# A change to a kernel

A Trainium2 kernel in Tile. Each change is traced through the code before it is run; then its result is given, and at the end why.

## The inputs

From the reference program:

~~~python
D_MODEL = 2048
BATCH = 1
SEQ = 512
DEPTH = 2
GRID_W = 64
CTX_LEN = 256
HEAD_DIM = 128
HALF_DIM = HEAD_DIM // 2
AXIS_FREQS = HEAD_DIM // 4
ROPE_THETA = 10000.0
N_HEADS_A = 8
N_KV_A = 2
N_HEADS_B = 8
N_KV_B = 2
G_A = N_HEADS_A // N_KV_A
G_B = N_HEADS_B // N_KV_B
Q_BLOCK = 128
WINDOW = 128
BAND = Q_BLOCK + 2 * WINDOW
ATTN_SCALE = HEAD_DIM ** -0.5
NEG_INF = -1e30
Q_W = (N_HEADS_A + N_HEADS_B) * HEAD_DIM
KV_A_W = N_KV_A * HEAD_DIM
KV_B_W = N_KV_B * HEAD_DIM
KV_W = 2 * KV_A_W + 2 * KV_B_W
ATTN_WIDTH = Q_W
EVEN_IN = Q_W + KV_W + ATTN_WIDTH
POOL_WIDTH = D_MODEL
POOL_SIZES = (2, 4, 8, 16)
N_POOL_GROUPS = len(POOL_SIZES)
POOL_GROUP = POOL_WIDTH // N_POOL_GROUPS
ODD_IN = 2 * POOL_WIDTH
EPS = 1e-6
N_EVEN = (DEPTH + 1) // 2
N_ODD = DEPTH // 2
DEPTH_2 = 1
SB_HEADS = D_MODEL // (2 * HEAD_DIM)
RET_HEADS = D_MODEL // (2 * HEAD_DIM)
SB_WIDTH = SB_HEADS * HEAD_DIM
RET_WIDTH = RET_HEADS * HEAD_DIM
MIX_WIDTH = SB_WIDTH + RET_WIDTH
RET_CHUNK = 128
def setup_inputs(seed=0):
    out = dict(first_inputs(seed))
    for name, value in second_inputs(seed + 1).items():
        if name != "x":
            out[name + "_2"] = value
    return out
def setup_inputs(seed=0):
    import zlib
    import numpy as np
    out = dict(_drawn_inputs(seed))
    spreads = {}
    factors = {'ev_pre_g': 2.772,
     'ev_post_g': 3.002,
     'ev_q_norm': 8.0,
     'ev_k_norm': 8.0,
     'ev_sink': 8.0,
     'od_post_g': 3.659,
     'norm_gain_2': 4.48,
     'sb_q_gain_2': 8.0,
     'sb_k_gain_2': 8.0,
     'ret_norm_gain_2': 8.0}
    for name, (base, spread) in spreads.items():
        noise = np.random.default_rng([zlib.crc32(name.encode()), seed]).standard_normal(out[name].shape)
        drawn = base * np.exp(spread * noise) if base else spread * noise
        out[name] = __import__('jax').numpy.asarray(drawn.astype(out[name].dtype))
    for name, factor in factors.items():
        out[name] = (out[name] * factor).astype(out[name].dtype)
    return out
~~~

## The kernel

This version passes the check below. Parts that the changes do not touch are left out, as marked.

~~~python
import heapq
from contextlib import ExitStack
import numpy as np
import concourse.bass as bass
import concourse.tile as tile
from concourse import mybir
from concourse._compat import with_exitstack
F32 = mybir.dt.float32
F32R = mybir.dt.float32r
AF = mybir.ActivationFunctionType
ALU = mybir.AluOpType
AX = mybir.AxisListType
PSUM = bass.MemoryType.PSUM
DRAM = bass.MemoryType.DRAM
D = 2048
T = 512
CT = 256
HD = 128
KT = D // 128
# ... lines 20 to 29 left out
    off = 0
# ... lines 31 to 73 left out
        self.now = 0
# ... lines 75 to 77 left out
        self.rate = 0.0
        self.credit = 0.0
    def at(self, dt, fn):
        self.n += 1
        heapq.heappush(self.q, (self.now + dt, self.n, fn))
    def tick(self):
        self.now += 1
        while self.q and self.q[0][0] <= self.now:
            heapq.heappop(self.q)[2]()
        if self.bg is not None:
            self.credit += self.rate
            while self.credit >= 1:
                self.credit -= 1
                if next(self.bg, None) is None:
                    break
# ... lines 93 to 98 left out
def kernel_body(ctx: ExitStack, tc: tile.TileContext, a):
    nc = tc.nc
    act, dve, pool_e, pe, sp = nc.scalar, nc.vector, nc.gpsimd, nc.tensor, nc.sync
    ctx.enter_context(tc.manual_schedule())
    nc.scalar.preload_act_table_set("natural_log_exp_and_others")
    gp = ctx.enter_context(tc.tile_pool(name="gp", bufs=1))
    wp = ctx.enter_context(tc.tile_pool(name="wp", bufs=3))
    lp = ctx.enter_context(tc.tile_pool(name="lp", bufs=3))
    pp = ctx.enter_context(tc.tile_pool(name="pp", bufs=1, space=PSUM))
    dp = ctx.enter_context(tc.tile_pool(name="dp", bufs=1, space=DRAM))
    g0 = pp.tile([128, 512], F32, name="g0")
    g1 = pp.tile([128, 512], F32, name="g1")
    bs = pp.tile([128, 1024], F32, name="bs")
    bt = pp.tile([128, 1024], F32, name="bt")
    bo = pp.tile([128, 512], F32, name="bo")
    bm = pp.tile([128, 512], F32, name="bm")
    S0, S1, T0, T1 = bs[:, 0:512], bs[:, 512:1024], bt[:, 0:512], bt[:, 512:1024]
    GB = [g0, g1]
    xd = dp.tile([KT, 128, T], F32, name="xd")
    yd = dp.tile([KT, 128, T], F32, name="yd")
    hhi = gp.tile([128, KT, T], F32R, name="hhi")
    hlo = [None] * KT
    vt = gp.tile([128, 384], F32, name="vt")
    cst = gp.tile([128, 706], F32, name="cst")
    ones = gp.tile([128, 128], F32, name="ones")
# ... lines 124 to 126 left out
    modv = gp.tile([128, 7, KT], F32, name="modv")
# ... lines 128 to 133 left out
    ident = cv("ident")
    tk = Ticker()
    def copy_a(out, in_):
        act.activation(out, in_, AF.Copy)
    def sub(out, x, y):
        dve.tensor_tensor(out=out, in0=x, in1=y, op=ALU.subtract)
    def add(out, x, y):
        dve.tensor_tensor(out=out, in0=x, in1=y, op=ALU.add)
    def mul(out, x, y):
        dve.tensor_tensor(out=out, in0=x, in1=y, op=ALU.mult)
    def split(src, hi, lo):
        copy_a(hi, src)
        sub(lo, src, hi)
    def mm3(out, ahi, alo, bhi, blo, start, stop):
        pe.matmul(out, lhsT=ahi, rhs=bhi, start=start, stop=False)
        pe.matmul(out, lhsT=ahi, rhs=blo, start=False, stop=False)
        pe.matmul(out, lhsT=alo, rhs=bhi, start=False, stop=stop)
    def rsqrt_mean(out, in_, n):
        act.activation(out, in_, AF.Ln, bias=eps_c, scale=1.0 / n)
        act.activation(out, out, AF.Exp, scale=-0.5)
    def silu_to(out, src, t1, t2):
        act.activation(t1, src, AF.Abs)
        act.activation(t1, t1, AF.Exp, scale=-1.0)
        act.activation(t1, t1, AF.Ln, bias=one_c)
        dve.scalar_tensor_tensor(out=t2, in0=src, scalar=0.0, in1=t1, op0=ALU.min, op1=ALU.subtract)
        act.activation(t2, t2, AF.Exp)
# ... lines 160 to 166 stand in the diff
            pcs, off = [], 0
# ... lines 168 to 216 stand in the diff
    kvw = ev_w[:, D:D + 1024]
    L1 = []
    def l1(kind, i):
        c0 = {"q": 0, "z": D + 1024, "kA": D, "vA": D + 256, "kB": D + 512, "vB": D + 768}[kind] + 128 * i
        L1.append((kind, i, c0))
# ... lines 222 to 240 left out
    spec_outer(1, [(kvw, 0, 1024)])
    for _, _, c0 in L1:
# ... lines 243 to 249 stand in the diff
    spec_wout(ev_o)
    spec_outer(1, [(od_w, 0, 512), (od_w, D, 384)])
    for j in L2:
# ... lines 253 to 255 left out
        else:
            c0 = 128 * j[1] + (D if j[0] == "z" else 0)
# ... lines 258 to 265 left out
    def kinner(bank, done):
        for c in range(2):
            hi, lo = feed.take()
# ... lines 269 to 277 left out
    def kouter(nk, width, items, pre):
        for c in range(KT // nk):
            hi, lo = feed.take()
            for kk in range(nk):
                k = c * nk + kk
                pre(k)
                for bank, off in items:
                    s = slice(kk * width + off, kk * width + off + 128)
                    mm3(bank, hi[:, s], lo[:, s], hhi[:, k, :], hlo[k], k == 0, k == KT - 1)
                tk.tick()
    st = ExitStack()
    sg = st.enter_context(tc.tile_pool(name="sg", bufs=1))
# ... lines 290 to 292 left out
    def vload(i, r, src, n, dst=None):
        sp.dma_start(out=vrow[r:r + n, i, :] if dst is None else vrow[r:r + n, i, dst[0]:dst[1]], in_=src)
    r16 = lambda v: v.rearrange("(r c) -> r c", c=128)
    vload(0, 0, r16(a["c"][0]), 16)
    vload(0, 16, r16(a["c_ctx"]), 16)
    vload(0, 32, r16(a["c_2"][0]), 16)
# ... lines 299 to 309 stand in the diff
    vload(1, 0, r16(a["od_mod_b"][0]), 48)
    vload(1, 48, r16(a["b_ada_2"][0]), 48)
# ... lines 312 to 334 left out
    def vcol(i, r, n=1):
        return vt[:, 128 * i + r:128 * i + r + n]
    csil = sg.tile([128, KT, 32], F32, name="csil")
    s1 = sg.tile([128, 48], F32, name="s1")
    s2 = sg.tile([128, 48], F32, name="s2")
    silu_to(sil, vt[:, 0:48], s1, s2)
    dve.memset(csil, 0.0)
    dve.tensor_copy(csil[:, :, 0], sil[:, 0:16])
    dve.tensor_copy(csil[:, :, 1], sil[:, 16:32])
    chi = sg.tile([128, KT, CT], F32R, name="chi")
# ... lines 345 to 384 stand in the diff
        for hf in range(2):
            s = ss.tile([128, 8, 256], F32, tag="slab", name="slab")
            for v in range(2):
                c0 = v * D + 128 * kb
                sp.dma_start(
                    out=s[:, :, 128 * v:128 * v + 128],
                    in_=modw[hf * 1024:(hf + 1) * 1024, c0:c0 + 128].rearrange("(k p) c -> p k c", p=128),
# ... lines 392 to 397 stand in the diff
    def start_gemv(kb):
        hs = slabs.pop(kb)
        for kt in range(16):
            j = kt % 4
# ... lines 402 to 410 left out
    def start_h(kb):
        ev = st2.pop(kb)
        for v in range(2):
            pe.matmul(bm[:, 256 + 2 * v:258 + 2 * v], lhsT=ev[:, 128 * v:128 * v + 128], rhs=cv("sel"), start=True, stop=True)
        ab = sg.tile([128, 4], F32, tag="ab", name="ab", bufs=2)
        dve.tensor_scalar(out=ab[:, 0:2], in0=bm[:, 256:258], scalar1=vcol(0, 48 + kb), scalar2=None, op0=ALU.add)
        dve.tensor_scalar(out=ab[:, 2:4], in0=bm[:, 258:260], scalar1=vcol(0, 64 + kb), scalar2=1.0, op0=ALU.add, op1=ALU.add)
# ... lines 418 to 424 stand in the diff
        hi, lo = feed.take()
        for bank, off in ((g0, 0), (g1, 128), (bo, 256)):
            mm3(bank, hi[:, off:off + 128], lo[:, off:off + 128], hhi[:, k, :], hlo[k], k == 0, k == 15)
# ... lines 428 to 440 stand in the diff
    MODS = {
        "ev_gate": (modw, 2 * D, 0, vcol(0, 48 + 32, 16)),
        "od_shift": (od_mw, 0, 0, vcol(1, 0, 16)),
        "od_scale": (od_mw, D, 0, vcol(1, 16, 16)),
        "od_gate": (od_mw, 2 * D, 0, vcol(1, 32, 16)),
# ... lines 446 to 449 left out
    done_mods = set()
    def mod_stream():
        jobs = [(n, ch, kt) for n in MODI for ch in range(4) for kt in range(16)]
        tiles = {}
# ... lines 454 to 532 stand in the diff
        if norm:
            s = pool.tile([128, T], F32, tag="t3", name="t3")
            act.activation(s, bank, AF.Square)
        mul(t1, bank, cos)
        mul(t2[0:64, :], bank[64:128, :], sin[0:64, :])
        mul(t2[64:128, :], bank[0:64, :], sin[64:128, :])
        if not norm:
            add(t1, t1, t2)
            finish(t1)
            return
        pool_e.tensor_tensor(out=t1, in0=t1, in1=t2, op=ALU.add)
        def later():
            pe.matmul(bm, lhsT=ones, rhs=s, start=True, stop=True)
# ... lines 546 to 552 stand in the diff
    cosg = ap.tile([128, T], F32, name="cosg")
    sing = ap.tile([128, T], F32, name="sing")
    def load_const(t, n):
        o, w = CONSTS[n]
        sp.dma_start(out=t, in_=a["consts"][:, o:o + w])
    def gain_tables(r, rs):
        load_const(cosg, "cos1")
        load_const(sing, "sin1")
        if r is not None:
# ... lines 562 to 569 stand in the diff
            ap.tile([128, T + CT], F32R, tag="khi", name="khi", bufs=2),
            ap.tile([128, T + CT], F32R, tag="klo", name="klo", bufs=2),
# ... lines 572 to 576 left out
    def k_done(h):
        def fin(t):
            if h < 2:
                split(t, kvt[h][0][:, 0:T], kvt[h][1][:, 0:T])
# ... lines 581 to 588 stand in the diff
                pe.transpose(bm[:, 128 * j:128 * j + 128], t[:, 128 * j:128 * j + 128], ident)
            b3 = bm[:, :].rearrange("p (s d) -> p s d", d=128)
            if h < 2:
# ... lines 592 to 604 stand in the diff
        for h in range(2):
            act.activation(jk[:, 0:128], ba[:, 128 * h:128 * h + 128], AF.Square, accum_out=ssk[:, 2 * t + h:2 * t + h + 1])
    rsqrt_mean(ssk, ssk, HD)
    for t in range(2):
        ba, bb = (S0, S1) if t == 0 else (T0, T1)
        kcs = tp.tile([128, 768], F32, tag="p", name="kcs")
        for h in range(4):
# ... lines 612 to 616 left out
            kc[t, h] = kt_
        for h in range(4):
            v = (ba if h < 2 else bb)[:, 256 + 128 * (h % 2):384 + 128 * (h % 2)]
            if h < 2:
# ... lines 621 to 641 stand in the diff
        t2 = pool.tile([128, T], F32, tag="t2", name="t2")
        o = pool.tile([128, T], F32, tag="zs", name="zs")
        silu_to(o, bank, t1, t2)
        zs[h] = o
    qt = {}
    def q_done(h, bank):
        def fin(t):
            qh = ap.tile([128, T], F32R, tag="qh", name="qh", bufs=2)
            ql = ap.tile([128, T], F32R, tag="ql", name="ql", bufs=2)
            split(t, qh, ql)
            qt[h] = (qh, ql)
# ... lines 653 to 657 left out
    def attn(h):
# ... lines 659 to 666 left out
        def scores(j):
# ... lines 668 to 680 left out
            sv = bs[:, n0:768]
# ... lines 682 to 697 left out
        def trans(j):
            p, n0 = pexp.pop(j)
            hf = j // 2
            if j % 2 == 0:
                pts[hf] = (
                    tp.tile([128, 6, 256], F32R, tag="pth", name="pth", bufs=1),
                    tp.tile([128, 6, 256], F32R, tag="ptl", name="ptl", bufs=1),
                )
            ph, pl = pts[hf]
            nb_ = (768 - n0) // 128
            for i in range(nb_):
                pe.transpose(bt[:, 128 * i:128 * i + 128], p[:, n0 + 128 * i:n0 + 128 * i + 128], ident)
            qs = slice(128 * (j % 2), 128 * (j % 2) + 128)
            base = blocks(j)[0] - (0 if isA else hf)
            nx = len(blocks(j))
            tv = bt[:, 0:128 * nb_].rearrange("p (s q) -> p s q", q=128)
            if isA:
                segs = [(0, 6, 0)]
            else:
                segs = [(0, nx, base), (nx, nx + 2, 3)] if base + nx != 3 else [(0, nx + 2, base)]
            for s0, s1_, d0 in segs:
                n = s1_ - s0
                split(tv[:, s0:s1_, :], ph[:, d0:d0 + n, qs], pl[:, d0:d0 + n, qs])
        def pv(hf):
            ph, pl = pts.pop(hf)
            vhi, vlo = kvt[kv][2], kvt[kv][3]
            o = bo[:, 256 * hf:256 * hf + 256]
            if isA:
                todo = [(i, i, 0, 256) for i in range(6)]
            else:
                todo = [(4, 3, 0, 256), (5, 4, 0, 256)]
                for s in range(hf, hf + 3):
                    js = [j for j in (2 * hf, 2 * hf + 1) if s in blocks(j)]
                    c0 = 128 * (js[0] - 2 * hf)
                    todo.append((s, s - hf, c0, c0 + 128 * len(js)))
            for n, (vi, sl, c0, c1) in enumerate(todo):
# ... lines 734 to 750 stand in the diff
        split(vraw[h], kvt[h][2], kvt[h][3])
    tk.rate = 1.0
    for n, (kind, i, c0) in enumerate(L1):
        def done(bank, kind=kind, i=i):
# ... lines 755 to 758 left out
            elif kind == "kB":
                rope_prep(bank, cosg, sing, tp, False, k_done(2 + i))
            else:
                v_done(i + (2 if kind == "vB" else 0), bank)
# ... lines 763 to 769 stand in the diff
        wout_kouter(banks)
        lay[0] += 1
# ... lines 772 to 774 left out
        wl = ws.enter_context(tc.tile_pool(name=f"wo{layer}", bufs=1))
        ot = wl.tile([128, KT, T], F32, name="ot") if layer < 3 else None
        xs_ = wl.tile([128, KT, T], F32, name="xs") if layer < 3 else None
        xl = {}
        accs = {}
        def load_x(m):
# ... lines 781 to 793 stand in the diff
            if layer == 1:
                t = xl.pop(m)
                b = [S0, S1][m % 2]
# ... lines 797 to 804 left out
        def evac(m, bank):
# ... lines 806 to 809 left out
            def tmp(n):
                return wl.tile([128, T], F32, tag=n if m else "a" + n, name=n, bufs=1)
# ... lines 812 to 824 left out
        def evac3(m, bank):
# ... lines 826 to 832 left out
            def later():
# ... lines 834 to 838 left out
                if m >= KT - 4:
                    sp.dma_start(out=a["out"][0, :, 128 * m:128 * m + 128].rearrange("(s p) f -> p s f", p=128),
                                 in_=ob[:, :, c:c + 128])
                elif m % 4 == 3:
                    sp.dma_start(out=a["out"][0, :, 128 * (m - 3):128 * m + 128].rearrange("(s p) f -> p s f", p=128), in_=ob)
# ... lines 844 to 850 stand in the diff
            ev(m, b)
        for m in range(3, KT):
# ... lines 853 to 867 left out
        add(t, t, T1)
        rsqrt_mean(nb_, t, D)
        sh, scn = ("od_shift", "od_scale") if layer == 1 else ("ad_shift", "ad_scale")
        def make_h(k):
# ... lines 872 to 879 stand in the diff
            if "dbg" in a:
                sp.dma_start(out=a["dbg"][3 + layer, k], in_=x_)
            mul(v, x_, nb_)
            act.activation(v, v, AF.Identity, bias=mcol(sh, k), scale=mcol(scn, k))
            split(v, hhi[:, k, :], hlo[k])
# ... lines 885 to 891 stand in the diff
    kouter7([(g0, 0), (g1, 128), (S0, 256), (S1, 384), (T0, 512), (T1, 640), (bo, 768)], mk)
    tk.drain()
    ws.close()
    st = ExitStack()
# ... lines 896 to 901 stand in the diff
        if m % 4 == 0:
            plt[g] = (ap.tile([128, 4, T], F32R, tag="plh", name="plh", bufs=2), ap.tile([128, 4, T], F32R, tag="pll", name="pll", bufs=2))
        up = tp.tile([128, T + 16], F32, tag="up", name="up")
# ... lines 905 to 907 left out
        cur = up
        lo, hi = 0, T + 16
        step = 1
        ww = 2
        while ww <= w:
# ... lines 913 to 919 left out
            cur, lo, hi = nx, lo2, hi2
# ... lines 921 to 933 left out
    def z2_done(m, bank):
        t1 = tp.tile([128, T], F32, tag="t1", name="t1")
        t2 = tp.tile([128, T], F32, tag="t2", name="t2")
        o = tp.tile([128, T], F32, tag="zs", name="zs", bufs=5)
# ... lines 938 to 944 left out
    for n, j in enumerate(L2):
        bank = GB[n % 2]
        if j[0] == "p":
            g, i = j[1], j[2]
            if i % 2 == 0:
                wcur = feed.take()
            hi, lo = (w_[:, :].rearrange("p (k c) -> p k c", c=256) for w_ in wcur)
            c = slice(128 * (i % 2), 128 * (i % 2) + 128)
            ph, pl = plt[g]
# ... lines 954 to 960 stand in the diff
        elif j[0] == "u":
            kinner(bank, lambda b, m=j[1]: u_done(m, b))
        else:
            kinner(bank, lambda b, m=j[1]: z2_done(m, b))
# ... lines 965 to 971 stand in the diff
    ap = st.enter_context(tc.tile_pool(name="ap3", bufs=1))
    tp = st.enter_context(tc.tile_pool(name="tp3", bufs=2))
# ... lines 974 to 987 left out
    zs = {}
    def qk_done(nm, h, bank):
        def fin(t):
            hi = ap.tile([128, T], F32R, tag=nm + "h", name=nm + "h", bufs=2)
            lo = ap.tile([128, T], F32R, tag=nm + "l", name=nm + "l", bufs=2)
            split(t, hi, lo)
            qk[nm, h] = (hi, lo)
# ... lines 995 to 997 left out
        s = tp.tile([128, T], F32, tag="t3", name="t3")
        act.activation(s, bank, AF.Square)
        g = gq if nm == "q" else vcol(2, 43)
        def later():
            pe.matmul(bm, lhsT=ones, rhs=s, start=True, stop=True)
            rsqrt_mean(s, bm, HD)
# ... lines 1004 to 1010 stand in the diff
        def later():
            for j in range(4):
                pe.transpose(bm[:, 128 * j:128 * j + 128], t[:, 128 * j:128 * j + 128], ident)
            b3 = bm[:, :].rearrange("p (s d) -> p s d", d=128)
            vh = ap.tile([128, 4, 128], F32R, tag="vh", name="vh", bufs=2)
            vl = ap.tile([128, 4, 128], F32R, tag="vl", name="vl", bufs=2)
            if h >= 8:
                mu = tp.tile([128, 4], F32, tag="mu", name="mu")
                vc = tp.tile([128, 4, 128], F32, tag="t2", name="t2")
                dve.reduce_sum(out=mu, in_=b3, axis=AX.X)
                dve.tensor_scalar(out=mu, in0=mu, scalar1=1.0 / HD, scalar2=None, op0=ALU.mult)
                sub(vc, b3, mu[:, :].unsqueeze(2).to_broadcast([128, 4, 128]))
# ... lines 1023 to 1029 stand in the diff
        kh, kl = qk.pop(("k", h))
        for i in range(4):
            s = slice(128 * i, 128 * i + 128)
            mm3(PS[i], kh[:, s], kl[:, s], qh[:, 128 * i:T], ql[:, 128 * i:T], True, True)
# ... lines 1034 to 1044 left out
    def sb_attn(h):
        d = {}
        def one():
# ... lines 1048 to 1060 left out
        def two():
# ... lines 1062 to 1071 left out
            for ps, c0, c1 in RNG:
                dve.tensor_tensor(out=zl[:, c0:c1], in0=zl[:, c0:c1], in1=ps, op=ALU.subtract)
                act.activation(zl[:, c0:c1], zl[:, c0:c1], AF.Exp)
            mask(zl)
            wh, wl_ = hl()
            split(zl, wh, wl_)
# ... lines 1078 to 1089 stand in the diff
            qk_scores(h)
            lg = float(np.log1p(-np.exp2(-5.0 - (h - 8))))
            dk = ap.tile([128, T], F32, tag="dk", name="dk", bufs=1)
            act.activation(dk, rel, AF.Exp, scale=lg)
# ... lines 1094 to 1100 left out
        def two():
            pv3(h, d["wh"], d["wl"])
            s = tp.tile([128, T], F32, tag="t3", name="t3")
            act.activation(s, bo, AF.Square)
            d["s"] = s
        def three():
# ... lines 1107 to 1119 stand in the diff
        elif n == "v":
# ... lines 1121 to 1136 stand in the diff
        kinner(GB[n % 2], lambda b, nm=nm, h=h: done3(nm, h, b))
    need("ad_gate")
    wout([g0, g1, T1], 3, st.close)
_INS = ["x", "c", "ctx", "c_ctx", "ev_mod_w", "ev_mod_b", "ev_pre_g", "ev_post_g", "ev_w_in", "ev_q_norm", "ev_k_norm",
# ... lines 1141 to 1158 left out
~~~

## The check

Each version is built for the chip and then run in the instruction-level simulator with its race detector on. The run must end, and the outputs must be finite and agree with the reference within bounds. A version can fail by a data race, a semaphore race, a deadlock, NaN or inf, wrong values, a read of memory that it has not written, or a refusal by the build. The simulator fills memory that was never written with NaN and refuses most reads of bytes that still belong to an earlier tile. Tile gives a tile its slot at its first write; tiles of one tag take their slots in the order in which the code first writes them, while other ready work may be reordered; a deadlock over slots is found when the kernel is built.

## Change 1, to the kernel above

~~~diff
--- before.py
+++ after.py
@@ -160,7 +160,7 @@
         mul(out, src, t2)
     specs = []
     def spec_inner(w, c0, k0, nk=8, nc_=128):
-        specs.append((nk * nc_, [(nk, nc_, 0, w[k0 * 128:(k0 + nk) * 128, c0:c0 + nc_])]))
+        specs.append((nk * nc_, [(nk, nc_, 0, w[k0 * 128:(k0 + nk) * 128, c0:c0 + nc_])], None))
     def spec_outer(nk, pieces):
         wtot = sum(n for _, _, n in pieces)
         for k0 in range(0, KT, nk):
@@ -168,49 +168,78 @@
             for w, c0, n in pieces:
                 pcs.append((nk, wtot, off, w[k0 * 128:(k0 + nk) * 128, c0:c0 + n]))
                 off += n
-            specs.append((nk * wtot, pcs))
+            specs.append((nk * wtot, pcs, None))
     class Feed:
         RAW = 4
         AHEAD = 2
         loaded = 0
-        split_n = 0
         cur = 0
         raw = {}
         tiles = {}
-        def load(self, i):
-            n, pcs = specs[i]
-            r = wp.tile([128, 1024], F32, tag="raw", name="raw", bufs=self.RAW)
-            for nk, w, off, src in pcs:
-                sp.dma_start(
-                    out=r[:, 0:nk * w].rearrange("p (k w) -> p k w", w=w)[:, :, off:off + src.shape[1]],
-                    in_=src.rearrange("(k p) c -> p k c", p=128),
-                )
-            self.raw[i] = r
+        split_done = set()
+        def load_more(self):
+            while self.loaded < len(specs):
+                i = self.loaded
+                if i >= self.RAW and i - self.RAW not in self.split_done:
+                    break
+                n, pcs, y0 = specs[i]
+                r = wp.tile([128, 1024], F32, tag="raw", name="raw", bufs=self.RAW)
+                if y0 is not None:
+                    if not (y0 in stored and y0 + 1 in stored):
+                        raise RuntimeError(f"y {y0} not stored")
+                    sp.dma_start(out=r[:, :].rearrange("p (k t) -> p k t", t=T), in_=yd[y0:y0 + 2].rearrange("k p t -> p k t"))
+                else:
+                    for nk, w, off, src in pcs:
+                        sp.dma_start(
+                            out=r[:, 0:nk * w].rearrange("p (k w) -> p k w", w=w)[:, :, off:off + src.shape[1]],
+                            in_=src.rearrange("(k p) c -> p k c", p=128),
+                        )
+                self.raw[i] = r
+                self.loaded += 1
         def do_split(self, i):
-            n = specs[i][0]
+            while i not in self.raw:
+                before = self.loaded
+                self.load_more()
+                assert self.loaded > before, i
+            n, _, y0 = specs[i]
             r = self.raw.pop(i)
-            hi = wp.tile([128, 1024], F32R, tag="whi", name="whi", bufs=self.AHEAD + 1)
-            lo = wp.tile([128, 1024], F32R, tag="wlo", name="wlo", bufs=self.AHEAD + 1)
-            split(r[:, 0:n], hi[:, 0:n], lo[:, 0:n])
-            self.tiles[i] = (hi, lo)
-        def prefetch(self):
+            if y0 is not None:
+                copy_a(hhi[:, y0:y0 + 2, :], r[:, :].rearrange("p (k t) -> p k t", t=T))
+                for j in range(2):
+                    sub(hlo[y0 + j], r[:, T * j:T * j + T], hhi[:, y0 + j, :])
+            else:
+                hi = wp.tile([128, 1024], F32R, tag="whi", name="whi", bufs=self.AHEAD + 1)
+                lo = wp.tile([128, 1024], F32R, tag="wlo", name="wlo", bufs=self.AHEAD + 1)
+                split(r[:, 0:n], hi[:, 0:n], lo[:, 0:n])
+                self.tiles[i] = (hi, lo)
+            self.split_done.add(i)
+        def prefetch(self, now):
+            n = 0
+            i = now
+            while i < len(specs) and n <= self.AHEAD:
+                if specs[i][2] is None:
+                    if i not in self.split_done:
+                        self.do_split(i)
+                    n += 1
+                i += 1
+            self.load_more()
+        def take(self):
             i = self.cur
-            lim = min(len(specs), i + self.AHEAD + 1)
-            while self.split_n < lim:
-                while self.loaded <= self.split_n:
-                    self.load(self.loaded)
-                    self.loaded += 1
-                self.do_split(self.split_n)
-                self.split_n += 1
-            while self.loaded < min(len(specs), self.split_n + self.RAW):
-                self.load(self.loaded)
-                self.loaded += 1
-        def take(self):
-            self.prefetch()
-            i = self.cur
-            self.cur += 1
+            while specs[i][2] is not None:
+                i += 1
+            self.prefetch(i)
+            self.cur = i + 1
             return self.tiles.pop(i)
+        def y_split(self, p):
+            for i in range(self.cur, len(specs)):
+                if specs[i][2] == 2 * p:
+                    self.do_split(i)
+                    return
     feed = Feed()
+    KEEP = 12
+    stored = set()
+    kept = {}
+    lay = [0]
     ev_w, od_w, w2 = a["ev_w_in"][0], a["od_w_in"][0], a["w_in_2"][0]
     ev_o, od_o, w2_o = a["ev_w_out"][0], a["od_w_out"][0], a["w_out_2"][0]
     pw = a["od_pool_w"][0]
@@ -243,7 +272,10 @@
         spec_inner(ev_w, c0, 0)
         spec_inner(ev_w, c0, 8)
     def spec_wout(w):
-        spec_outer(2, [(w, 0, 384)])
+        for p in range(KT // 2):
+            if 2 * p < KEEP:
+                specs.append((2 * T, None, 2 * p))
+            specs.append((768, [(2, 384, 0, w[p * 256:(p + 1) * 256, 0:384])], None))
         for m in range(3, KT):
             spec_inner(w, 128 * m, 0)
             spec_inner(w, 128 * m, 8)
@@ -299,11 +331,12 @@
     vload(0, 48, r16(a["ev_mod_b"][0]), 48)
     vload(0, 96, r16(a["ev_pre_g"][0]), 16)
     vload(0, 112, r16(a["ev_post_g"][0]), 16)
-    srcs = [(a["x"][0], t) for t in range(4)] + [(a["ctx"][0], t) for t in range(2)]
     def load_tok(i):
-        src, t = srcs[i]
+        src, nt = (a["x"][0], 4) if i < 4 else (a["ctx"][0], 2)
+        w = D // nt
+        c0 = w * (i if i < 4 else i - 4)
         x_t = ss.tile([128, D], F32, tag="slab", name="xtok")
-        sp.dma_start(out=x_t, in_=src[t * 128:(t + 1) * 128, :])
+        sp.dma_start(out=x_t[:, :].rearrange("p (t c) -> p t c", c=w), in_=src[:, c0:c0 + w].rearrange("(t p) c -> p t c", p=128))
         return x_t
     sp.dma_start(out=cst[:, 0:706], in_=a["consts"][:, 0:706])
     toks = {i: load_tok(i) for i in range(4)}
@@ -345,40 +378,39 @@
     clo = [None] * KT
     xn = [gp.tile([128, T], F32, tag=f"hl{k}", name=f"xn{k}") for k in range(KT)]
     cn = [sg.tile([128, CT], F32, tag=f"cl{k}", name=f"cn{k}") for k in range(KT)]
-    sq = sg.tile([128, 12], F32, name="sq")
-    rs = sg.tile([128, 6], F32, name="rs")
+    sqx = sg.tile([128, 4, 4], F32, name="sqx")
+    sqc = sg.tile([128, 2, 2], F32, name="sqc")
+    rs = sg.tile([128, 4], F32, name="rs")
     rbc = sg.tile([128, T + CT], F32, name="rbc")
-    def sums(i):
-        for hf in range(2):
-            act.activation(bs, toks[i][:, 1024 * hf:1024 * hf + 1024], AF.Square, accum_out=sq[:, 2 * i + hf:2 * i + hf + 1])
-    def bcast(i0, i1, bank, c0):
-        n = i1 - i0
-        sv = sq[:, 2 * i0:2 * i1].rearrange("p (i t) -> p i t", t=2)
-        add(rs[:, i0:i1], sv[:, :, 0], sv[:, :, 1])
-        rsqrt_mean(rs[:, i0:i1], rs[:, i0:i1], D)
+    def bcast(sq, n, bank, c0):
+        dve.reduce_sum(out=rs[:, 0:n], in_=sq, axis=AX.X)
+        rsqrt_mean(rs[:, 0:n], rs[:, 0:n], D)
         dg = sg.tile([128, 4, 128], F32, tag="dg", name="dg")
-        for i in range(i0, i1):
-            dve.tensor_scalar(out=dg[:, i - i0, :], in0=ident, scalar1=rs[:, i:i + 1], scalar2=None, op0=ALU.mult)
+        for i in range(n):
+            dve.tensor_scalar(out=dg[:, i, :], in0=ident, scalar1=rs[:, i:i + 1], scalar2=None, op0=ALU.mult)
         pe.matmul(bank[:, 0:128 * n], lhsT=ones, rhs=dg[:, 0:n, :], start=True, stop=True)
-        dve.tensor_copy(rbc[:, c0:c0 + 128 * n], bank[:, 0:128 * n])
-    for i in range(4):
-        sums(i)
-    bcast(0, 4, T0, 0)
-    tbanks = [g0, g1, bo, T1]
-    for k in range(KT):
-        b = tbanks[k % 4]
-        for i in range(4):
-            pe.transpose(b[:, 128 * i:128 * i + 128], toks[i][:, 128 * k:128 * k + 128], ident)
-        mul(xn[k], b, rbc[:, 0:T])
-    for i in (4, 5):
-        toks[i] = load_tok(i)
-        sums(i)
-    bcast(4, 6, T0, T)
-    for k in range(KT):
-        b = tbanks[k % 4]
-        for i in range(2):
-            pe.transpose(b[:, 128 * i:128 * i + 128], toks[4 + i][:, 128 * k:128 * k + 128], ident)
-        mul(cn[k], b[:, 0:CT], rbc[:, T:T + CT])
+        copy_a(rbc[:, c0:c0 + 128 * n], bank[:, 0:128 * n])
+    tbanks = [g0, g1, bo, T1, S0, S1]
+    nbk = 0
+    for i in range(6):
+        nt = 4 if i < 4 else 2
+        w = D // nt
+        x_t = toks.pop(i)
+        sq = (sqx if i < 4 else sqc)[:, :, i if i < 4 else i - 4]
+        for t in range(nt):
+            act.activation(bt[:, 0:w] if w > 512 else T0, x_t[:, w * t:w * t + w], AF.Square, accum_out=sq[:, t:t + 1])
+        for j in range(w // 128):
+            k = (w // 128) * (i if i < 4 else i - 4) + j
+            b = tbanks[nbk % 6] if i < 4 else [g0, g1, bo, S0, S1][nbk % 5]
+            nbk += 1
+            for t in range(nt):
+                pe.transpose(b[:, 128 * t:128 * t + 128], x_t[:, w * t + 128 * j:w * t + 128 * j + 128], ident)
+            dve.tensor_copy(xn[k] if i < 4 else cn[k], b[:, 0:128 * nt])
+        if i + 4 < 6:
+            toks[i + 4] = load_tok(i + 4)
+        if i == 3:
+            bcast(sqx, 4, bm, 0)
+    bcast(sqc, 2, bm, T)
     modw = a["ev_mod_w"][0]
     def load_slab(kb):
         hs = []
@@ -392,6 +424,7 @@
                 )
             hs.append(s)
         return hs
+    feed.load_more()
     slabs = {0: load_slab(0)}
     slabs[1] = load_slab(1)
     st2 = {}
@@ -418,7 +451,8 @@
         dve.tensor_scalar(out=ab[:, 2:4], in0=ab[:, 2:4], scalar1=vcol(0, 96 + kb), scalar2=None, op0=ALU.mult)
         for src, hi, lo, n, v, pl, tag in ((xn, hhi, hlo, T, 0, gp, "hl"), (cn, chi, clo, CT, 1, sg, "cl")):
             t = sg.tile([128, T], F32, tag="ht", name="ht", bufs=2)
-            act.activation(t[:, 0:n], src[kb], AF.Identity, bias=ab[:, v:v + 1], scale=ab[:, 2 + v:3 + v])
+            mul(t[:, 0:n], src[kb], rbc[:, (0 if v == 0 else T):(T if v == 0 else T + CT)])
+            act.activation(t[:, 0:n], t[:, 0:n], AF.Identity, bias=ab[:, v:v + 1], scale=ab[:, 2 + v:3 + v])
             lo[kb] = pl.tile([128, n], F32R, tag=f"{tag}{kb}", name=f"{tag}{kb}")
             split(t[:, 0:n], hi[:, kb, :], lo[kb])
     def start_mm(k):
@@ -428,13 +462,12 @@
         for bank, tt, off in ((S0, 0, 0), (S1, 0, 512), (T0, 1, 0), (T1, 1, 512)):
             s = slice(128 * tt, 128 * tt + 128)
             mm3(bank, chi[:, k, s], clo[k][:, s], hi[:, off:off + 512], lo[:, off:off + 512], k == 0, k == 15)
-    for kb in range(KT + 2):
+    for kb in range(KT + 1):
         if kb < KT:
             start_gemv(kb)
-        if kb >= 2:
-            start_mm(kb - 2)
-        if kb < KT:
             start_h(kb)
+        if kb >= 1:
+            start_mm(kb - 1)
     st.close()
     MODI = {"ev_gate": 0, "od_shift": 1, "od_scale": 2, "od_gate": 3, "ad_shift": 4, "ad_scale": 5, "ad_gate": 6}
     od_mw, ad_mw = a["od_mod_w"][0], a["w_ada_2"][0]
@@ -454,79 +487,102 @@
         def load(i):
             n, ch, kt = jobs[i]
             w, c0, _, _ = MODS[n]
-            s = lp.tile([128, 512], F32, tag="ms", name="ms", bufs=2)
+            s = lp.tile([128, 512], F32, tag="ms", name="ms", bufs=4)
             sp.dma_start(out=s, in_=w[kt * 128:(kt + 1) * 128, c0 + 512 * ch:c0 + 512 * ch + 512])
             tiles[i] = s
-        load(0)
+        def fin1(n, ch, acc):
+            for j in range(4):
+                pe.matmul(bm[32 * j:32 * j + 32, 0:128], lhsT=ones[:, 0:32], rhs=acc[:, 128 * j:128 * j + 128], start=True, stop=True)
+            me = lp.tile([128, 128], F32, tag="mev", name="mev", bufs=1)
+            dve.tensor_copy(me, bm[:, 0:128])
+            return me
+        def fin2(n, ch, me):
+            bias = MODS[n][3]
+            pe.transpose(bm[:, 128:256], me, ident)
+            add(modv[:, MODI[n], 4 * ch:4 * ch + 4], bm[:, 128:256].rearrange("p (j r) -> p j r", r=32)[:, :, 0],
+                bias[:, 4 * ch:4 * ch + 4])
+            if ch == 3:
+                mv = modv[:, MODI[n], :]
+                if n == "ev_gate":
+                    mul(mv, mv, vcol(0, 112, 16))
+                elif n == "od_gate":
+                    mul(mv, mv, vcol(1, 112, 16))
+                elif n == "od_scale":
+                    dve.scalar_tensor_tensor(out=mv, in0=mv, scalar=1.0, in1=vcol(1, 96, 16), op0=ALU.add, op1=ALU.mult)
+                elif n == "ad_scale":
+                    dve.scalar_tensor_tensor(out=mv, in0=mv, scalar=1.0, in1=vcol(2, 16, 16), op0=ALU.add, op1=ALU.mult)
+                done_mods.add(n)
+        PRE = 3
+        for i in range(PRE):
+            load(i)
+        pend = None
         for i, (n, ch, kt) in enumerate(jobs):
-            if i + 1 < len(jobs):
-                load(i + 1)
+            if i + PRE < len(jobs):
+                load(i + PRE)
             s = tiles.pop(i)
             w, c0, so, bias = MODS[n]
             sc = sil[:, so + kt:so + kt + 1]
             if kt == 0:
-                acc = lp.tile([128, 512], F32, tag="macc", name="macc", bufs=1)
+                acc = lp.tile([128, 512], F32, tag="macc", name="macc", bufs=2)
                 dve.tensor_scalar(out=acc, in0=s, scalar1=sc, scalar2=None, op0=ALU.mult)
             else:
                 dve.scalar_tensor_tensor(out=acc, in0=s, scalar=sc, in1=acc, op0=ALU.mult, op1=ALU.add)
+            if pend is not None and kt == 5:
+                pend = (pend[0], pend[1], fin1(*pend))
+            if pend is not None and kt == 8:
+                fin2(*pend)
+                pend = None
+            if kt == 15:
+                pend = (n, ch, acc)
             yield True
-            if kt == 15:
-                for j in range(4):
-                    pe.matmul(bm[32 * j:32 * j + 32, 0:128], lhsT=ones[:, 0:32], rhs=acc[:, 128 * j:128 * j + 128], start=True, stop=True)
-                me = lp.tile([128, 128], F32, tag="mev", name="mev", bufs=1)
-                dve.tensor_copy(me, bm[:, 0:128])
-                yield True
-                pe.transpose(bm[:, 128:256], me, ident)
-                add(modv[:, MODI[n], 4 * ch:4 * ch + 4], bm[:, 128:256].rearrange("p (j r) -> p j r", r=32)[:, :, 0],
-                    bias[:, 4 * ch:4 * ch + 4])
-                if ch == 3:
-                    mv = modv[:, MODI[n], :]
-                    if n == "ev_gate":
-                        mul(mv, mv, vcol(0, 112, 16))
-                    elif n == "od_gate":
-                        mul(mv, mv, vcol(1, 112, 16))
-                    elif n == "od_scale":
-                        dve.scalar_tensor_tensor(out=mv, in0=mv, scalar=1.0, in1=vcol(1, 96, 16), op0=ALU.add, op1=ALU.mult)
-                    elif n == "ad_scale":
-                        dve.scalar_tensor_tensor(out=mv, in0=mv, scalar=1.0, in1=vcol(2, 16, 16), op0=ALU.add, op1=ALU.mult)
-                    done_mods.add(n)
-                yield True
+        me = fin1(*pend)
+        yield True
+        fin2(pend[0], pend[1], me)
+        yield True
     tk.bg = mod_stream()
     def need(*names):
         while not all(n in done_mods for n in names):
             next(tk.bg)
     def mcol(n, m):
         return modv[:, MODI[n], m:m + 1]
-    stored = set()
-    lay = [0]
     def store_y(k, yt):
+        if k >= KEEP:
+            kept[k] = yt
+            return
         sp.dma_start(out=yd[k], in_=yt)
         if "dbg" in a:
             sp.dma_start(out=a["dbg"][lay[0], k], in_=yt)
         stored.add(k)
     def wout_kouter(banks):
-        yl = {}
-        def load(k):
-            assert k in stored, k
-            t = lp.tile([128, T], F32, tag="yl", name="yl", bufs=2)
-            sp.dma_start(out=t, in_=yd[k])
-            yl[k] = t
-        def sp_(k):
-            if k < KT:
-                t = yl.pop(k)
-                split(t, hhi[:, k, :], hlo[k])
-        load(0), load(1)
-        sp_(0)
-        load(2)
-        sp_(1)
-        def pre(k):
-            if k + 3 < KT:
-                load(k + 3)
-            sp_(k + 2)
         rate, tk.rate = tk.rate, 0.0
-        kouter(2, 384, [(b, 128 * i) for i, b in enumerate(banks)], pre)
+        items = [(b, 128 * i) for i, b in enumerate(banks)]
+        def ysplit(k):
+            if k >= KT:
+                return
+            if k < KEEP:
+                if k % 2 == 0:
+                    feed.y_split(k // 2)
+            else:
+                split(kept.pop(k), hhi[:, k, :], hlo[k])
+        for k in range(4):
+            ysplit(k)
+        for p in range(KT // 2):
+            hi, lo = feed.take()
+            for kk in range(2):
+                k = 2 * p + kk
+                for bank, off in items:
+                    s = slice(kk * 384 + off, kk * 384 + off + 128)
+                    mm3(bank, hi[:, s], lo[:, s], hhi[:, k, :], hlo[k], k == 0, k == KT - 1)
+                tk.tick()
+            ysplit(2 * p + 4)
+            ysplit(2 * p + 5)
         tk.rate = rate
         stored.clear()
+    ytags = [None]
+    def y_tile(k):
+        if k >= KEEP:
+            return ap.tile([128, T], F32, tag=ytags[0][k - KEEP], name="yk", bufs=1)
+        return tp.tile([128, T], F32, tag="y", name="y", bufs=1)
     def rope_prep(bank, cos, sin, pool, norm, finish):
         t1 = pool.tile([128, T], F32, tag="t1", name="t1")
         t2 = pool.tile([128, T], F32, tag="t2", name="t2")
@@ -546,7 +602,7 @@
             rsqrt_mean(s, bm, HD)
             mul(t1, t1, s)
             finish(t1)
-        tk.at(1, later)
+        tk.at(2, later)
     st = ExitStack()
     ap = st.enter_context(tc.tile_pool(name="ap", bufs=1))
     tp = st.enter_context(tc.tile_pool(name="tp", bufs=2))
@@ -562,8 +618,8 @@
             dve.tensor_scalar(out=cosg, in0=cosg, scalar1=vcol(2, r), scalar2=None, op0=ALU.mult)
             dve.tensor_scalar(out=sing, in0=sing, scalar1=vcol(2, rs), scalar2=None, op0=ALU.mult)
     gain_tables(41, 45)
-    kraw = {h: ap.tile([128, T + CT], F32, name=f"kraw{h}") for h in (2, 3)}
-    vraw = {h: ap.tile([128, 6, 128], F32, name=f"vraw{h}") for h in (2, 3)}
+    kraw = {h: ap.tile([128, T + CT], F32, tag=f"kraw{h}", name=f"kraw{h}") for h in (2, 3)}
+    vraw = {h: ap.tile([128, 6, 128], F32, tag=f"vraw{h}", name=f"vraw{h}") for h in (2, 3)}
     kvt = {}
     def kv_alloc(h):
         kvt[h] = [
@@ -581,8 +637,8 @@
             else:
                 copy_a(kraw[h][:, 0:T], t)
         return fin
-    def v_done(h, bank):
-        t = tp.tile([128, T], F32, tag="t1", name="t1")
+    def v_done(h, bank, tag="t1"):
+        t = tp.tile([128, T], F32, tag=tag, name="t1")
         copy_a(t, bank)
         def later():
             for j in range(4):
@@ -592,13 +648,12 @@
                 split(b3, kvt[h][2][:, 0:4, :], kvt[h][3][:, 0:4, :])
             else:
                 copy_a(vraw[h][:, 0:4, :], b3)
-        tk.at(1, later)
+        tk.at(2, later)
     rope_prep(g0, cosg, sing, tp, True, k_done(0))
     rope_prep(g1, cosg, sing, tp, True, k_done(1))
-    tk.tick()
-    v_done(0, bo)
+    v_done(0, bo, "zs")
     ssk = ap.tile([128, 4], F32, name="ssk")
-    jk = tp.tile([128, T], F32, tag="t3", name="jk")
+    jk = tp.tile([128, T], F32, tag="y", name="jk", bufs=1)
     kc = {}
     for t in range(2):
         ba, bb = (S0, S1) if t == 0 else (T0, T1)
@@ -621,21 +676,22 @@
                 split(v, kvt[h][2][:, 4 + t, :], kvt[h][3][:, 4 + t, :])
             else:
                 copy_a(vraw[h][:, 4 + t, :], v)
-    def ctx_k():
-        for h in range(4):
-            b = S0 if h < 2 else S1
-            for t in range(2):
-                o = 256 * (h % 2) + 128 * t
-                pe.transpose(b[:, o:o + 128], kc[t, h], ident)
-            s = b[:, 256 * (h % 2):256 * (h % 2) + 256]
-            if h < 2:
-                kg = tp.tile([128, T], F32, tag="t3", name="t3")
-                dve.tensor_scalar(out=kg[:, 0:256], in0=s, scalar1=vcol(2, 41), scalar2=None, op0=ALU.mult)
-                split(kg[:, 0:256], kvt[h][0][:, T:T + CT], kvt[h][1][:, T:T + CT])
-            else:
-                copy_a(kraw[h][:, T:T + CT], s)
-    tk.at(2, ctx_k)
-    tk.at(3, lambda: gain_tables(40, 44))
+    def ctx_k(h):
+        b = S0 if h < 2 else S1
+        for t in range(2):
+            o = 256 * (h % 2) + 128 * t
+            pe.transpose(b[:, o:o + 128], kc[t, h], ident)
+        v = b[:, 256 * (h % 2):256 * (h % 2) + 256]
+        if h < 2:
+            kg = tp.tile([128, T], F32, tag="t3", name="t3")
+            dve.tensor_scalar(out=kg[:, 0:256], in0=v, scalar1=vcol(2, 41), scalar2=None, op0=ALU.mult)
+            split(kg[:, 0:256], kvt[h][0][:, T:T + CT], kvt[h][1][:, T:T + CT])
+        else:
+            copy_a(kraw[h][:, T:T + CT], v)
+    for h in range(4):
+        tk.at(2 + h, lambda h=h: ctx_k(h))
+    tk.at(1, lambda: gain_tables(40, 44))
+    ytags[0] = ["kraw2", "vraw2", "kraw3", "vraw3"]
     zs = {}
     def z_done(h, bank, pool):
         t1 = pool.tile([128, T], F32, tag="t3", name="t3")
@@ -734,17 +790,19 @@
                 mm3_t = (o[:, c0:c1], vhi[:, vi, :], vlo[:, vi, :], ph[:, sl, c0:c1], pl[:, sl, c0:c1])
                 mm3(*mm3_t, n == 0, n == len(todo) - 1)
         def fin():
-            y = tp.tile([128, T], F32, tag="y", name="y", bufs=1)
+            y = y_tile(h)
             mul(y, bo, zs.pop(h))
             store_y(h, y)
         b0 = 3
         tk.at(b0, lambda: scores(0))
-        tk.at(b0 + 2, lambda: (scores(1), trans(0)))
-        tk.at(b0 + 4, lambda: (scores(2), trans(1)))
-        tk.at(b0 + 5, lambda: pv(0))
-        tk.at(b0 + 6, lambda: (scores(3), trans(2)))
-        tk.at(b0 + 8, lambda: trans(3))
-        tk.at(b0 + 9, lambda: (pv(1), fin()))
+        tk.at(b0 + 2, lambda: scores(1))
+        tk.at(b0 + 3, lambda: trans(0))
+        tk.at(b0 + 4, lambda: scores(2))
+        tk.at(b0 + 5, lambda: trans(1))
+        tk.at(b0 + 6, lambda: scores(3))
+        tk.at(b0 + 7, lambda: (pv(0), trans(2)))
+        tk.at(b0 + 9, lambda: trans(3))
+        tk.at(b0 + 11, lambda: (pv(1), fin()))
     def kv_switch(h):
         kv_alloc(h)
         split(kraw[h], kvt[h][0], kvt[h][1])
@@ -763,7 +821,7 @@
             if kind == "q" and i == 7:
                 tk.at(2, lambda: gain_tables(None, None))
             if kind == "kB":
-                tk.at(3, lambda: kv_switch(2 + i))
+                tk.at(6, lambda: kv_switch(2 + i))
         kinner(GB[n % 2], done)
     need("ev_gate")
     def wout(banks, layer, close):
@@ -781,13 +839,13 @@
             if m >= KT:
                 return
             if layer == 1:
-                t = lp.tile([128, 4, 128], F32, tag="yl", name="yl", bufs=2)
+                t = wl.tile([128, 4, 128], F32, tag="yl", name="yl", bufs=2)
                 sp.dma_start(out=t, in_=a["x"][0, :, 128 * m:128 * m + 128].rearrange("(s p) c -> p s c", p=128))
                 xl[m] = t
             elif layer == 2:
                 sp.dma_start(out=xs_[:, m, :], in_=xd[m])
             else:
-                t = lp.tile([128, T], F32, tag="yl", name="yl", bufs=2)
+                t = wl.tile([128, T], F32, tag="yl", name="yl", bufs=2)
                 sp.dma_start(out=t, in_=xd[m])
                 xl[m] = t
         def x_ready(m):
@@ -844,7 +902,7 @@
             if m == KT - 1:
                 later()
             else:
-                tk.at(1, later)
+                tk.at(2, later)
         ev = evac if layer < 3 else evac3
         load_x(0), load_x(1)
         for m, b in enumerate(banks):
@@ -872,8 +930,8 @@
             if k >= KT:
                 return
             x_ = xs_[:, k, :]
-            u = wl.tile([128, T], F32, tag="s1", name="u", bufs=1)
-            v = wl.tile([128, T], F32, tag="s2", name="v", bufs=1)
+            u = wl.tile([128, T], F32, tag=["s1", "s3"][k % 2], name="u", bufs=1)
+            v = wl.tile([128, T], F32, tag=["s2", "s4"][k % 2], name="v", bufs=1)
             mul(u, ot[:, k, :], rb)
             add(x_, x_, u)
             sp.dma_start(out=xd[k], in_=x_)
@@ -885,7 +943,9 @@
         return ws, make_h
     def kouter7(items, mk):
         mk(0), mk(1)
+        rate, tk.rate = tk.rate, 0.0
         kouter(1, 896, items, lambda k: mk(k + 2))
+        tk.rate = rate
     tk.rate = 1.0
     ws, mk = wout([g0, g1, bm], 1, st.close)
     tk.rate = 1.35
@@ -896,6 +956,7 @@
     ap = st.enter_context(tc.tile_pool(name="ap2", bufs=1))
     tp = st.enter_context(tc.tile_pool(name="tp2", bufs=2))
     plt = {}
+    ytags[0] = ["yk0", "yk1", "yk2", "yk3"]
     def u_done(m, bank):
         g = m // 4
         w = POOLS[g]
@@ -954,7 +1015,7 @@
             for k in range(4):
                 mm3(bank, hi[:, k, c], lo[:, k, c], ph[:, k, :], pl[:, k, :], k == 0, k == 3)
             m = 4 * g + i
-            y = tp.tile([128, T], F32, tag="y", name="y", bufs=1)
+            y = y_tile(m)
             dve.scalar_tensor_tensor(out=y, in0=bank, scalar=vcol(2, m), in1=zs2.pop(m), op0=ALU.mult, op1=ALU.mult)
             store_y(m, y)
             tk.tick()
@@ -965,7 +1026,7 @@
     need("od_gate")
     ws, mk = wout([S0, S1, T1], 2, st.close)
     tk.rate = 1.0
-    kouter7([(g0, 0), (S0, 128), (g1, 256), (S1, 384), (T0, 512), (T1, 640), (bo, 768)], mk)
+    kouter7([(S1, 0), (T1, 128), (T0, 256), (bo, 384), (g0, 512), (g1, 640), (S0, 768)], mk)
     tk.drain()
     ws.close()
     st = ExitStack()
@@ -1004,7 +1065,7 @@
             t = tp.tile([128, T], F32, tag="t1", name="t1")
             dve.scalar_tensor_tensor(out=t, in0=bank, scalar=g, in1=s, op0=ALU.mult, op1=ALU.mult)
             fin(t)
-        tk.at(1, later)
+        tk.at(2, later)
     def v3_done(h, bank):
         t = tp.tile([128, T], F32, tag="t1", name="t1")
         copy_a(t, bank)
@@ -1023,7 +1084,7 @@
                 b3 = vc
             split(b3, vh, vl)
             vv[h] = (vh, vl)
-        tk.at(1, later)
+        tk.at(2, later)
         (sb_attn if h < 8 else ret_attn)(h)
     def qk_scores(h):
         qh, ql = qk.pop(("q", h))
@@ -1078,12 +1139,12 @@
             d.update(wh=wh, wl=wl_)
         def three():
             pv3(h, d["wh"], d["wl"])
-            y = tp.tile([128, T], F32, tag="y", name="y", bufs=1)
+            y = y_tile(h)
             mul(y, bo, zs.pop(h))
             store_y(h, y)
-        tk.at(2, one)
-        tk.at(6, two)
-        tk.at(10, three)
+        tk.at(3, one)
+        tk.at(7, two)
+        tk.at(11, three)
     def ret_attn(h):
         d = {}
         def one():
@@ -1107,13 +1168,13 @@
             s = d["s"]
             pe.matmul(bm, lhsT=ones, rhs=s, start=True, stop=True)
             rsqrt_mean(s, bm, HD)
-            y = tp.tile([128, T], F32, tag="y", name="y", bufs=1)
+            y = y_tile(h)
             dve.scalar_tensor_tensor(out=y, in0=bo, scalar=vcol(2, 32 + h - 8), in1=s, op0=ALU.mult, op1=ALU.mult)
             mul(y, y, zs.pop(h))
             store_y(h, y)
-        tk.at(2, one)
-        tk.at(5, two)
-        tk.at(7, three)
+        tk.at(3, one)
+        tk.at(6, two)
+        tk.at(8, three)
     def done3(n, h, b):
         if n == "z":
             z_done(h, b, tp)
@@ -1121,16 +1182,13 @@
             v3_done(h, b)
         else:
             qk_done(n, h, b)
-    done3("q", 0, g0)
-    done3("k", 0, g1)
-    tk.tick()
-    done3("q", 1, S0)
-    done3("k", 1, S1)
-    tk.tick()
-    done3("z", 0, bo)
     v_hold = tp.tile([128, T], F32, tag="vhold", name="vhold", bufs=1)
-    copy_a(v_hold, T1)
-    v3_done(0, T0)
+    v3_done(0, g0)
+    copy_a(v_hold, g1)
+    done3("z", 0, S0)
+    done3("q", 0, S1)
+    done3("k", 0, T0)
+    tk.at(5, lambda: (done3("q", 1, T1), done3("k", 1, bo)))
     for n, (nm, h) in enumerate(L3):
         if n == 2:
             v3_done(1, v_hold)
~~~

### Trace

1. Hunks in order.
- `spec_inner`/`spec_outer`: a third field, `None`.
- `Feed`: `load_more`, `do_split`, `prefetch(now)`, `take`, `y_split`; tags `raw` (4), `whi`/`wlo` (3); DRAM `yd`; `hhi`, `hlo`. `KEEP` and `kept` are new; `stored` and `lay` move up.
- `spec_wout`: Y specs are woven between weight specs.
- `load_tok` and the statistics: column blocks, `sqx`, `sqc`, `rs`, banks g0, g1, bo, T1, S0, S1, with bm for the broadcast.
- Early `feed.load_more()`; `start_h` multiplies by `rbc`; the start loop is one trip shorter.
- `mod_stream`: `ms` 4, `macc` 2, `fin1`/`fin2` delayed.
- `store_y`, `wout_kouter`, `y_tile`; delays in rope, v, ctx_k, attn, kv_switch.
- `yl` moves to `wl`; `make_h` tags alternate; `kouter7` sets rate 0; the layer 3 start uses a new bank map and delays.

2. Names. `KEEP`, `stored`, `kept` and `lay` follow `feed = Feed()` but precede the `spec_wout` calls and every `load_more`, so each closure finds its value. All users of `specs` in the diff unpack three fields.

3. Can the feed stall? Let Y0 sit at index s, so Yp = s+2p and Wp = s+2p+1 for p ≤ 5; W6 = s+12, W7 = s+13. Index i loads when i-4 is split.
- At the last take before the layer end (s-1), the splits are s-1, W0, W1. W1 = s+3 needs s-1, already split. Y0 and Y1 occupy raw slots.
- `for k in range(4): ysplit(k)` splits Y0 and Y1. Take of W0 also wants W2 = s+5: Y2 = s+4 needs s, done; s+5 needs W0, done.
- Middle, p=3: W5 = s+11 needs s+7 = W3, just split; Y5 = s+10 needs Y3, split after p=1.
- End, p=4: W6 = s+12 needs s+8 = Y4, split after p=2.
`assert self.loaded > before` is never hit and at most four raw tiles live. Each slot's release is emitted before its next write.

4. Could the load raise `y {y0} not stored`? Y0 and Y1 are reached at take s-3, needing y 0 to 3. Y5 is reached about p=1 to 2 and needs y 10 and 11. Layer 2 stores m in group order; early heads finish long before. The job lists L1, L2, L3 are left out, but the low indices are stored early in any head-ordered list.

5. Is y 15 ready at `kept.pop(15)`? That pop follows p=5, when 12 ticks have passed in `wout_kouter`. The last attention step moves from `b0 + 9` = 12 to `b0 + 11` = 14. If a q job came last, the pop would raise KeyError. Layer 1 accumulates into bm (`wout([g0, g1, bm], 1, st.close)`) and `wout_kouter(banks)` directly follows the `def`. z last is likely. Then at least the ticks of one `kinner` are gained.

6. How many ticks per `kinner`? Its body is left out. `pth` has one slot: in the old code trans(0) at 5 and pv(1) at 12 of adjacent heads require a head period of at least 7, so with q and z per head about four ticks a job. Then y 15 comes at about tick 10 of the kouter, before 12. This is an inference, not a printed line.

7. New attention timing with a period of 8. pv(1) of head h is at 14 and trans(0) of h+1 at 8+6 = 14. The heap breaks ties by `self.n`, and head h was pushed first, so the old tile is consumed before the slot is rewritten. Inside a head, pv(0) and trans(2) share tick 10 with pv first. `p` tiles: scores at 3, 5, 7, 9, trans at 6, 8, 10, 12, next head's scores at 11, 13; never above two. qh of h+2 is written at 16 at the earliest, after scores(3) at 9.

8. Kept tiles reuse `kraw2`, `vraw2`, `kraw3`, `vraw3`. Heads 12 to 15 use kv 3, so both `kv_switch` calls, which read these tiles last, precede the first write of y 12. 512 columns fit the 768-column slot.

9. Does a Y split overwrite live `hhi`? It is called only in `wout_kouter`, after the last `kinner` of the layer's L1, L2 or L3 jobs; Tile orders the write behind the matmuls. The load of `yd` comes after both stores in program order, and Tile waits on completion, the order the Trainium skill's DMA page asks for.

10. Token block: i<4 gives w=512 and k=4i+j; the context gives w=1024, k=8(i-4)+j. Squares go to T0, or to all of bt for context, where the bank list drops T1. `sq[:, t:t+1]` takes one column; reducing X sums the blocks per token. Every `sqx`/`sqc` element is written before `bcast`. `rbc` 0:512 and 512:768 are written before `start_h`. Scaling the raw x by `rbc` there equals the removed scaling.

11. In `start_h`, `lo[kb]` takes the slot of `xn[kb]` (tag `hl`). The only late reader is `mul`, emitted before the `sub` that first writes `lo`. This closes.

12. `mod_stream`: `acc` is read at kt 5 of the next chunk; two `macc` slots hold both. Four `ms` tiles match three ahead plus the current one. The final chunk is flushed after the loop, so `need("ad_gate")` ends. `fin1` and `fin2` each leave nothing in bm. During the bm accumulation `tk.rate = 0.0` stops the stream.

13. Layer 1 start: two rope tiles hold `t1` and `t3` until tick 2; `v_done(0, bo, "zs")` and `jk` on `y` keep off those tags. `gain_tables(40, 44)` at tick 1 follows the two ropes' reads of `cosg`, which are immediate. ctx_k(3) at tick 5 precedes attn work.

14. Layer 3 bank map. Old offsets: q0 0, q1 128, k0 256, k1 384, v0 512, v1 640, z0 768. New: S1, T1, T0, bo, g0, g1, S0. The `done3` calls agree: q0 S1, k0 T0, v0 g0, v1 g1, z0 S0, q1 T1, k1 bo.

15. Do T1 and bo survive to tick 5? `one` of head 0 runs at tick 3 and writes `PS`, whose definition is left out. The widths 512, 384, 256, 128 fit three banks, and `wout([g0, g1, T1], 3, ...)` suggests T1 is not among them. bo is next written by the pv work, at tick 7 or later.

16. At tick 5 two `t3` squares become live for q1 and k1. If the first L3 job were another q or k, a third live `t3` would deadlock. The remaining head 1 work is z1, whose `t3` use is immediate, so that order is likely; the list is left out.

17. Space: `ms` adds 4096 B, `macc` 2048 B, layer 2 kept tiles 8192 B; `yl` moves pools. The total cannot be formed.

18. Weighing: no printed line gives a certain fault. The riskiest access is `kept.pop(15)` together with T1/bo held to tick 5, closed by the tick inference of step 6 and the bank map of steps 14 and 15. The forecast is a pass, with residual risk of a builder failure from ticks, slots or space.

Verdict before the run: it passes the check (chance of passing: 75 in 100).

### Result

The version passed the check.

## Why change 1 passed

A near version deadlocked:

~~~text
DeadlockException: Deadlock detected!
Tile t3_13907 (needed by I-13908, InstActivation from kernel.py::1060) is waiting for a slot of tag 't3' (without tag= or offset=, a tile's tag is its name) of pool 'tp3' (bufs=2); all of that tag's slots are held by t3_13900, t3_13902.
Tile raw_13949 (needed by I-13950, InstDMACopy from kernel.py::193) is waiting for a slot of tag 'raw' (without tag= or offset=, a tile's tag is its name) of pool 'wp' (bufs=4); all of that tag's slots are held by raw_13763, raw_13799, raw_13835, raw_13862.
If the tiles on a line above must be live at the same time, raise bufs= for their tag or give some of them another tag.
[cut]
~~~

From that version to this one:

~~~diff
--- before.py
+++ after.py
@@ -1027,5 +1027,5 @@
     ws, mk = wout([S0, S1, T1], 2, st.close)
     tk.rate = 1.0
-    kouter7([(g0, 0), (S0, 128), (g1, 256), (S1, 384), (T0, 512), (T1, 640), (bo, 768)], mk)
+    kouter7([(S1, 0), (T1, 128), (T0, 256), (bo, 384), (g0, 512), (g1, 640), (S0, 768)], mk)
     tk.drain()
     ws.close()
@@ -1143,7 +1143,7 @@
             mul(y, bo, zs.pop(h))
             store_y(h, y)
-        tk.at(2, one)
-        tk.at(6, two)
-        tk.at(10, three)
+        tk.at(3, one)
+        tk.at(7, two)
+        tk.at(11, three)
     def ret_attn(h):
         d = {}
@@ -1173,7 +1173,7 @@
             mul(y, y, zs.pop(h))
             store_y(h, y)
-        tk.at(2, one)
-        tk.at(5, two)
-        tk.at(7, three)
+        tk.at(3, one)
+        tk.at(6, two)
+        tk.at(8, three)
     def done3(n, h, b):
         if n == "z":
@@ -1183,14 +1183,11 @@
         else:
             qk_done(n, h, b)
-    done3("q", 0, g0)
-    done3("k", 0, g1)
-    tk.tick()
-    done3("q", 1, S0)
-    done3("k", 1, S1)
-    tk.tick()
-    done3("z", 0, bo)
     v_hold = tp.tile([128, T], F32, tag="vhold", name="vhold", bufs=1)
-    copy_a(v_hold, T1)
-    v3_done(0, T0)
+    v3_done(0, g0)
+    copy_a(v_hold, g1)
+    done3("z", 0, S0)
+    done3("q", 0, S1)
+    done3("k", 0, T0)
+    tk.at(5, lambda: (done3("q", 1, T1), done3("k", 1, bo)))
     for n, (nm, h) in enumerate(L3):
         if n == 2:
~~~

The fragile place is the `t3` tag at the start of layer 3. Pool `tp3` gives it two slots. `qk_done` writes `s` there with `act.activation(s, bank, AF.Square)`, and its last reader is in `later`, now at `tk.at(2, later)`.

The near version still called `done3("q", 0, g0)` and `done3("k", 0, g1)`, ticked once, and called `done3("q", 1, S0)`. After one tick neither `later` had been written, so a third `s` needed a slot. The message fits: `t3_13907`, needed by an InstActivation at line 1060, waits while `t3_13900` and `t3_13902` hold both slots. Counted from the hunk headers, line 1060 is `act.activation(s, bank, AF.Square)` in `qk_done`, so this is q1 behind q0 and k0. The wait of `raw_13949` is likely a consequence. The older kernel had `tk.at(1, later)`, so the same single tick released both.

What keeps this version right is `tk.at(5, lambda: (done3("q", 1, T1), done3("k", 1, bo)))`: q0 and k0 finish at tick 2. The new bank map leaves T1 and bo holding q1 and k1 until then. `tk.at(3, one)` matters too: `v3_done(0, g0)` now comes first, so at tick 2 `one` would pop `qk` before the q0 and k0 `later` filled it. The deciding rule, that under `tc.manual_schedule()`, which keeps each engine's written order, a tile waits in vain for a slot whose releasing reader is held behind that tile's own first write, comes from the message and the code.

On a chip. No chip run of this version is shown, and a pass in the simulator leaves that open.

The trace in hindsight. The forecast was right, but step 18 named `kept.pop(15)` and the T1/bo hold as riskiest, not `t3` across q0, k0 and q1; step 16 came closest.
False: step 3, "W3, just split": W3 is split at the take for p=1, W5 at p=3.
Step 4, "Y0 and Y1 are reached at take s-3": Y0 loads once s-4 is split, at take s-6; Y1 once s-2 is split, at take s-4.
Incomplete: step 16, "whose `t3` use is immediate, so that order is likely". The use is immediate, but `z_done` also needs a `t3` slot, so between ticks 5 and 7 it would block.
Steps 4, 5, 6, 15 and 16 leaned on left-out lines. The pass settles the tick, slot, bank and space doubts for the build and simulator only.

To carry over. When a deferred last read moves from one tick to two, recount per tag how many tiles are first written before it, including at hand-written startup calls with a single `tk.tick()` between them.
